# A change to a kernel

A Trainium2 kernel in raw Bass. Each change is traced through the code before it is run; then its result is given, and at the end why.

## The inputs

From the reference program:

~~~python
D_MODEL = 1024
BATCH = 1
SEQ = 512
DEPTH = 2
HEAD_DIM = 64
N_ATTN_HEADS = 8
N_IDX_HEADS = 4
IDX_DIM = 64
TOPK_MAX = 256
POOL_WINDOWS = (2, 4, 8, 16)
N_POOL_GROUPS = 4
POOL_GROUP_DIM = 64
N_MEM_HEADS = 4
N_MEM = 256
D_FF = 2816
Q_BLOCK = 128
EPS = 1e-6
ATTN_W = N_ATTN_HEADS * HEAD_DIM
POOL_W = N_POOL_GROUPS * POOL_GROUP_DIM
MEM_W = N_MEM_HEADS * HEAD_DIM
D_MIX = ATTN_W + POOL_W + MEM_W
IN_SIZES = (ATTN_W, ATTN_W, ATTN_W, N_IDX_HEADS * IDX_DIM, IDX_DIM, N_IDX_HEADS, POOL_W, MEM_W)
IN_OFFSETS = tuple(sum(IN_SIZES[:i + 1]) for i in range(len(IN_SIZES) - 1))
D_IN = sum(IN_SIZES)
kernel_name = "hybrid_dsa_pool_memory_macaron"
_drawn_inputs = setup_inputs
def setup_inputs(seed: int = 0) -> dict:
    key = jax.random.key(seed)
    ks = jax.random.split(key, 24)
    f32 = jnp.float32
    def nrm(k, shape, fan_in):
        return jax.random.normal(k, shape, f32) * (fan_in ** -0.5)
    def gain(k, shape):
        return 1.0 + 0.02 * jax.random.normal(k, shape, f32)
    return {
        "x": jax.random.normal(ks[0], (BATCH, SEQ, D_MODEL), f32),
        "mem": jax.random.normal(ks[1], (BATCH, N_MEM, D_MODEL), f32),
        "ffn1_norm": gain(ks[2], (DEPTH, D_MODEL)),
        "ffn1_gate": nrm(ks[3], (DEPTH, D_MODEL, D_FF), D_MODEL),
        "ffn1_up": nrm(ks[4], (DEPTH, D_MODEL, D_FF), D_MODEL),
        "ffn1_down": nrm(ks[5], (DEPTH, D_FF, D_MODEL), D_FF),
        "mix_norm": gain(ks[6], (DEPTH, D_MODEL)),
        "mem_norm": gain(ks[7], (DEPTH, D_MODEL)),
        "w_in": nrm(ks[8], (DEPTH, D_MODEL, D_IN), D_MODEL),
        "q_norm": gain(ks[9], (DEPTH, HEAD_DIM)),
        "k_norm": gain(ks[10], (DEPTH, HEAD_DIM)),
        "w_pool": nrm(ks[11], (DEPTH, N_POOL_GROUPS, POOL_GROUP_DIM, POOL_GROUP_DIM), POOL_GROUP_DIM),
        "pool_scale": gain(ks[12], (DEPTH, POOL_W)),
        "w_mem_kv": nrm(ks[13], (DEPTH, D_MODEL, 2 * MEM_W), D_MODEL),
        "mq_norm": gain(ks[14], (DEPTH, HEAD_DIM)),
        "mk_norm": gain(ks[15], (DEPTH, HEAD_DIM)),
        "w_out": nrm(ks[16], (DEPTH, D_MIX, D_MODEL), D_MIX),
        "ffn2_norm": gain(ks[17], (DEPTH, D_MODEL)),
        "ffn2_gate": nrm(ks[18], (DEPTH, D_MODEL, D_FF), D_MODEL),
        "ffn2_up": nrm(ks[19], (DEPTH, D_MODEL, D_FF), D_MODEL),
        "ffn2_down": nrm(ks[20], (DEPTH, D_FF, D_MODEL), D_FF),
    }
def setup_inputs(seed=0):
    import zlib
    import numpy as np
    out = dict(_drawn_inputs(seed))
    spreads = {}
    factors = {'ffn1_norm': 3.304,
     'mix_norm': 2.688,
     'mem_norm': 8.0,
     'q_norm': 8.0,
     'k_norm': 8.0,
     'pool_scale': 4.439,
     'mq_norm': 8.0,
     'mk_norm': 8.0,
     'ffn2_norm': 4.679}
    for name, (base, spread) in spreads.items():
        noise = np.random.default_rng([zlib.crc32(name.encode()), seed]).standard_normal(out[name].shape)
        drawn = base * np.exp(spread * noise) if base else spread * noise
        out[name] = __import__('jax').numpy.asarray(drawn.astype(out[name].dtype))
    for name, factor in factors.items():
        out[name] = (out[name] * factor).astype(out[name].dtype)
    return out
~~~

## The kernel

This version passes the check below. Parts that the changes do not touch are left out, as marked.

~~~python
import concourse.bass as bass
from concourse import mybir
P = 128
D = 1024
T = 512
LAYERS = 2
HD = 64
HEADS = 8
IDX_HEADS = 4
MEM_HEADS = 4
MEM = 256
FF = 2816
# ... lines 13 to 18 left out
FC = FF // P
# ... lines 20 to 32 left out
CLASSIC = 4
FAST = FC - CLASSIC
# ... lines 35 to 53 left out
C_ID = 0
C_ONES = C_ID + P
# ... lines 56 to 62 left out
ROOT_ROW = HD + IDX_HEADS
# ... lines 64 to 85 left out
def build(nc, x_t, mem_t, weights, pool_w, params, consts, out):
# ... lines 87 to 113 left out
    par = new("par", LAYERS * PARAMS)
# ... lines 115 to 143 left out
    negmax, rowsum, rinv, rq = (
        place(name, UNITS, small + i * UNITS * 4)
        for i, name in enumerate(("negmax", "rowsum", "rinv", "rq")))
# ... lines 147 to 177 left out
    bank = [nc.alloc_psum_tensor(f"bank{i}", [P, 512], f32) for i in range(8)]
# ... lines 179 to 181 left out
    def con(at, n=1, parts=P):
        return const[0:parts, at:at + n]
# ... lines 184 to 296 left out
    def unit(n):
        s, h = divmod(n, UNITS_PER_TILE)
# ... lines 299 to 301 left out
    def group_end(g):
        s, is_mem = divmod(g, 2)
        return s * UNITS_PER_TILE + (UNITS_PER_TILE if is_mem else HEADS)
    group_after = {group_end(g): g for g in range(2 * TT)}
# ... lines 306 to 328 left out
    def raw_loaded(eng, l, e, s, up):
        n = FFN_BASE[e] + 2 * CLASSIC + up
        if isinstance(s, int):
# ... lines 332 to 336 left out
    def half_of(t, par, n=HALF):
# ... lines 338 to 358 left out
    def group_start(g):
        return group_end(g) - (MEM_HEADS if g % 2 else HEADS)
# ... lines 361 to 371 left out
    with nc.Block() as block:
        @block.sync
        def _(sp):
# ... lines 375 to 390 left out
            def refill(l, n, i=0):
# ... lines 392 to 394 left out
                elif is_fast(n):
                    e = 0 if n < FFN_SLOTS else 1
                    s, up = divmod(n - FFN_BASE[e] - 2 * CLASSIC, 2)
                    sp.wait_ge(a22_lo_ready if up else s_sum_ready[4],
                               2 * i + ((l * 2 + e) * FAST + s + 1))
# ... lines 400 to 402 left out
            def refills(l, first, last):
                n = (last - first) // RING
                with sp.Fori(0, n) as i:
# ... lines 406 to 423 left out
        def _(pool):
# ... lines 425 to 435 left out
            def pooling(l):
                wait_apart(pool, proj_ready, l * PROJ + PROJ)
                for i in range(2):
# ... lines 439 to 444 left out
                    if i == 0:
                        shifted_sum(HD, wb, wa, 2)
                    else:
                        shifted_sum(0, wb, wa, 2)
                        shifted_sum(0, wa, wb, 4)
                        shifted_sum(HD, wb, wa, 8)
                    for half, w in enumerate((wa, wb)):
                        p = slice(half * HD, (half + 1) * HD)
# ... lines 453 to 470 left out
            def rests(l, first, last):
                n = (last - first) // RING
                with pool.Fori(0, n) as i:
# ... lines 474 to 477 left out
            def ffn(l, e):
# ... lines 479 to 483 left out
                def rest_sum(i, s):
                    pool.wait_ge(s_hi_ready[i], s + (q * FAST + 1))
# ... lines 486 to 495 left out
                with pool.Fori(1, FAST - 1) as s:
# ... lines 497 to 500 left out
                rest_sum(3, FAST - 1)
                rest(l, base + 2 * FC)
                rest_sum(4, FAST - 1)
# ... lines 504 to 527 left out
        def _(pe):
            def lo_ready_of(l, n, off=0):
                if l * SLOTS + n < BEGUN and isinstance(off, int):
# ... lines 531 to 533 left out
            def mm(out_, lhsT, rhs, start=True, stop=True):
                return nc.tensor.matmul(out_, lhsT, rhs, start=start, stop=stop, skip_group_check=True)
            def passes(out_, w, act, start, stop):
                (whi, wlo), (ahi, alo) = w, act
                mm(out_, whi, ahi, start, False)
                mm(out_, whi, alo, False, False)
                return mm(out_, wlo, ahi, False, stop)
# ... lines 541 to 545 left out
            def project_first(l, ph, n):
                def with_hi(i, k, part):
                    mm(bank[i][:, :], weight(place_of(l, n + i), k * P)[part], chunk(h_hi, k),
# ... lines 549 to 572 left out
                for i in range(2):
                    for k in range(DC):
                        if i == 0:
                            pe.wait_ge(lo_ready, (l * 3 + ph) * DC + (k + 1))
                        last = mm(bank[i][:, :], weight(place_of(l, n + i), k * P)[0], chunk(h_lo, k),
# ... lines 578 to 585 left out
            def token_sums(l, ph):
                pe.wait_ge(consts_loaded, 16)
                pe.wait_ge(ssq_ready, l * 3 + (ph + 1))
                mm(bank[4][:, :], con(C_ONES, P),
# ... lines 590 to 597 left out
            def ffn(l, e):
# ... lines 599 to 606 left out
                def at(s):
                    return s + (q * FAST + 1)
# ... lines 609 to 625 left out
                def period(s, par):
                    first = isinstance(s, int) and s == 0
                    early = isinstance(s, int) and s < 2
                    pe.wait_ge(g_lo_ready, at(s))
                    if first:
                        pe.wait_ge(rms_ready, l * 3 + (ph + 1))
                    elif early:
                        pe.wait_ge(gu_free, (q + 1) * CLASSIC + 1)
                    else:
                        pe.wait_ge(silu0_ready, at(s - 2))
                    product(1, a_bank(par), "b11", par, True, True, first)
                    pe.wait_ge(s_lo_ready[2], at(s))
                    if not early:
                        pe.wait_ge(up0_ready, at(s - 2))
                    product(6, bank[5 + par][:, 0:HALF], "t2", par, True, True, first)
                    if not first:
                        finish_up0(s - 1, 1 - par, isinstance(s, int) and s == 1)
                        if not (isinstance(s, int) and s == 1):
                            finish_gate1(s - 1, 1 - par)
                    pe.wait_ge(base_ready, at(s))
                    product(2, a_bank(par), "b21", par, False, True, first)
                    def begin_gate1():
                        pe.wait_ge(s_lo_ready[1], at(s))
                        if not early:
                            pe.wait_ge(gate1_ready, at(s - 2))
                        product(5, c_bank(par), "t1", par, True, True, first)
                    def finish_up1():
                        pe.wait_ge(s_lo_ready[3], at(s))
                        pe.wait_ge(part_ready, at(s))
                        product(7, bank[5 + par][:, 0:HALF], "t3", par, False, True, first)
                    if isinstance(s, int) and s == FAST - 1:
                        finish_up1()
                        begin_gate1()
                    else:
                        begin_gate1()
                        if isinstance(s, int) and s == 1:
                            finish_gate1(0, 1 - par, True)
                        finish_up1()
# ... lines 664 to 672 left out
                period(0, 0)
                period(1, 1)
                with pe.Fori(1, FAST // 2 - 1) as i:
                    period(i * 2, 0)
                    period(i * 2 + 1, 1)
                period(FAST - 2, 0)
                period(FAST - 1, 1)
                finish_up0(FAST - 1, 1)
                finish_gate1(FAST - 1, 1)
                pe.sem_inc(slot_done, 2 * FAST)
                down_at = ffn_at + 2 * FC
                def down(f, off, start=False, stop=False, **part):
                    if isinstance(f, int):
# ... lines 686 to 690 left out
                    pos = place_of(l, down_at + off + (f if isinstance(f, int) else 0))
                    accumulate(pos, a_lo[:, ds(fo, T)], a_hi[:, ds(fo, T)], start, stop, **part)
                pe.wait_ge(gu_free, (q + 1) * CLASSIC + 2)
                pe.wait_ge(gate1_ready, at(FAST - 2))
                down(0, 0, start=True, banks=(2, 3, 4, 5, 7))
                pe.wait_ge(silu0_ready, at(FAST - 1))
                down(0, 0, start=True, banks=(0,), at=5)
                pe.wait_ge(up0_ready, at(FAST - 1))
                down(0, 0, start=True, banks=(6,), at=6)
                pe.wait_ge(gate1_ready, at(FAST - 1))
                down(0, 0, start=True, banks=(1,), at=7)
                down(0, 1)
                with pe.Fori(0, (FC - 2) // RING - 1) as i:
# ... lines 704 to 707 left out
            def mix(l):
                def at(name, i=0):
                    return MIX_BASE[name] + i
                def heads_sum(g):
# ... lines 712 to 718 left out
                    for s in range(QT):
                        last = mm(bank[6][s * STRIP:(s + 1) * STRIP, :], con(C_SEL, STRIP),
                                  squares[s % MQT if g == 2 else s])
                    last.then_inc(zsum_done, 1)
                def root_columns(g):
# ... lines 724 to 726 left out
                    for i in range(TT):
                        last = nc.tensor.transpose(bank[7][:, i * P:(i + 1) * P],
                                                   hrms[g][:, i * P:(i + 1) * P], con(C_ID, P))
# ... lines 730 to 748 left out
                def dots(i):
                    if i >= 2:
                        pe.wait_ge(relu_ready, l * 12 + (i - 1) * IDX_HEADS)
                    for hp in range(0, IDX_HEADS, 2):
                        at_q = (hp // 2) * T + i * P
                        for part, (tq, tk) in enumerate(((idx_hi, idx_hi), (idx_hi, idx_lo),
                                                         (idx_lo, idx_hi))):
                            for half in range(2):
                                p = slice(half * HD, (half + 1) * HD)
                                last = mm(bank[hp + half][:, 0:(i + 1) * P], tq[p, at_q:at_q + P],
# ... lines 759 to 764 left out
                for i in range(TT):
                    last = nc.tensor.transpose(bank[3][:, i * P:(i + 1) * P], iw[:, i * P:(i + 1) * P],
                                               con(C_ID, P))
# ... lines 768 to 774 left out
                for i in range(MT):
                    last = mm(bank[2][:, i:i + 1], sq[:, i * P:(i + 1) * P], con(C_ONES, 1))
# ... lines 777 to 820 left out
                for part, hr in enumerate((hr_hi, hr_lo)):
                    for s in range(QT):
                        rows = slice(s * STRIP, (s + 1) * STRIP)
                        last = mm(bank[4 + s][:, :], spread[rows, :], hr[rows, :], part == 0, part == 1)
# ... lines 825 to 833 left out
                for c in range(MQT):
                    for i in range(MT):
                        last = nc.tensor.transpose(bank[4][:, c * MEM + i * P:c * MEM + (i + 1) * P],
                                                   mk_n[:, i * MEM + c * P:i * MEM + (c + 1) * P],
                                                   con(C_ID, P))
# ... lines 839 to 841 left out
                def pool_map(i):
# ... lines 843 to 848 left out
                    mm(bank[7 - i][:, :], chunk(wpool, i, P),
# ... lines 850 to 855 left out
                    for k in ks:
                        last = passes(bank[5][:, :], weight(place_of(l, n), k * P),
                                      pair(h_hi, h_lo, k * T), k == RAMP[0][0], k == RAMP[4][-1])
                    if ks == RAMP[4]:
                        last.then_inc(slot_done, 1)
                def out_chunk(k, banks=range(DC), done=0):
                    n, c = at("out", k), OUT_ORDER[k]
                    if done < ACC:
                        lo_ready_of(l, n)
                    accumulate(place_of(l, n), chunk(y_hi, c), chunk(y_lo, c), k == 0, k == DC - 1,
                               banks, done)
                def fill(b):
                    if b == 0:
                        pe.wait_ge(ypool_lo, (l + 1) * 2)
                    if b in (0, 1, 4):
                        pe.wait_ge(lm_ready, l * UNITS + (UNITS - 2 + (0, 1, 4).index(b)))
                    else:
                        pe.wait_ge(pt_ready[b % 2], (l + 1) * (UNITS // 2))
                    at_fill = FILL_ORDER.index(b)
                    out_chunk(0, [b], at_fill)
                    out_chunk(1, [b], at_fill)
                def logits(n):
                    i, h, is_mem, blocks = unit(n)
                    if n >= 2:
                        pe.wait_ge(lm_ready, l * UNITS + (n - 1))
                    if n == 2:
                        pe.wait_ge(mk_lo_ready, l + 1)
                    j = h // 2
                    if i == TT - 1:
                        pe.wait_ge(zlo_ready, l * ZT + ((2 * QT if is_mem else QT) + j + 1))
                    if is_mem:
                        keys = slice(j * MEM, (j + 1) * MEM)
                        (qh, ql), (kh, kl) = (zmq_hi[j], zmq_lo[j]), (zmk_hi[:, keys], zmk_lo[:, keys])
                    else:
                        (qh, ql), (kh, kl) = (zq_hi[j], zq_lo[j]), (zk_hi[j], zk_lo[j])
                    for part, (zq, zk) in enumerate(((qh, kh), (qh, kl), (ql, kh))):
                        for half in range(2):
                            p = slice(half * HD, (half + 1) * HD)
                            last = mm(logit_bank[(n + half) % 3][:, 0:blocks * P],
                                      zq[p, i * P:(i + 1) * P], zk[p, 0:blocks * P],
                                      part == 0, part == 2)
                            if part == 2:
                                last.then_inc(logit_done[half], 1)
                def transpose_p(n):
                    i, h, is_mem, blocks = unit(n)
                    pe.wait_ge(p_ready, l * UNITS + (n + 1))
                    if n >= 2:
                        pe.wait_ge(pt_ready[n % 2], l * (UNITS // 2) + n // 2)
                    for b in range(blocks):
                        last = nc.tensor.transpose(bank[2 + n % 2][:, b * P:(b + 1) * P],
                                                   prob[n % 4][:, b * P:(b + 1) * P], con(C_ID, P))
                    last.then_inc(ptp_done, 1)
                def times_v(n):
                    i, h, is_mem, blocks = unit(n)
                    for half in range(2):
                        pe.wait_ge(pt_ready[half], l * (UNITS // 2) + (n // 2 + 1))
                    g = 2 * (TT - 1 - i) + is_mem
                    if h == 0 and g >= 2:
                        pe.wait_ge(y_ready, l * 2 * TT + (g - 1))
                    if h == 0 and g > pools_after and is_mem:
                        pe.wait_ge(ypool_lo, (l + 1) * 2)
                    if g == 1 and h == 0:
                        pe.wait_ge(hrms_ready, (l + 1) * ROOT_GROUPS)
                    if n == 0:
                        pe.wait_ge(proj_ready, (l + 1) * PROJ)
                    j = h // 2
                    for b in range(blocks):
                        for half in range(2):
                            at_v = (h + half) * HD
                            val = kv[:, b * T + MEM + at_v:b * T + MEM + at_v + HD] if is_mem else \
                                v[:, b * T + at_v:b * T + at_v + HD]
                            last = mm(y_bank(g)[half * HD:(half + 1) * HD, j * P:(j + 1) * P], val,
                                      pt[(n + half) % 4][:, b * P:(b + 1) * P], b == 0, b == blocks - 1)
                            if b == blocks - 1:
                                last.then_inc(pv_done[half], 1)
                def spread_sums(g):
                    pe.wait_ge(rinv_ready, l * 2 * TT + (g + 1))
                    if g == 0:
                        pe.wait_ge(rq_ready, (l + 1) * 2)
                    if g >= 1:
                        pe.wait_ge(rt_ready, l * 2 * TT + g)
                    if g > pools_after:
                        pe.wait_ge(ypool_lo, l * 2 + 1)
                    for at_n in range(group_start(g), group_end(g)):
                        j, h = divmod(at_n - group_start(g), 2)
                        last = mm(bank[7][h * HD:(h + 1) * HD, j * P:(j + 1) * P],
                                  rinv[:, at_n:at_n + 1].broadcast_to([P, HD]), con(C_ID, P))
                    last.then_inc(rt_done, 1)
                for n in range(0, UNITS + LAG + 2, 2):
                    if n < UNITS:
                        logits(n)
                    if n in RAMP:
                        pool_part(RAMP[n])
                    if n in POOL_UNITS:
                        pool_map(POOL_UNITS.index(n))
                    if 0 <= n - LAG < UNITS:
                        transpose_p(n - LAG)
                        transpose_p(n - LAG + 1)
                    if n - 2 in group_after:
                        spread_sums(group_after[n - 2])
                    if 0 <= n - LAG - 2 < UNITS:
                        times_v(n - LAG - 2)
                    for b in FILL.get(n, ()):
                        fill(b)
                pe.wait_ge(yt_lo, l * 2 * TT + (2 * TT - 1))
                out_chunk(0, [5], len(FILL_ORDER))
                out_chunk(1, [5], len(FILL_ORDER))
                free = FILL_ORDER + [5]
                out_chunk(2, free)
                pe.wait_ge(yt_lo, (l + 1) * 2 * TT)
                for k in range(3):
                    out_chunk(k, [6, 7], len(free))
                for k in range(3, DC):
                    out_chunk(k)
            def warm(n):
                for _ in range(n):
                    mm(bank[7][:, :], a_hi[:, 0:P], a_hi[:, 0:T])
            pe.sem_inc(slot_done, RING)
            pe.wait_ge(zeros_ready, 1)
            warm(WARM_FIRST)
            for l in range(LAYERS):
                ffn(l, 0)
                mix(l)
                ffn(l, 1)
        @block.scalar
        def _(act):
            def prepare(l, ph, gain, last_slot):
                for j in range(DC):
                    act.wait_ge(x_new, (l * 3 + ph) * DC + (j + 1))
                    nc.scalar.activation(chunk(h_hi, j), chunk(x, j), ACT.Copy,
                                         scale=par[:, ds(l * PARAMS + (gain + j), 1)])\
                        .then_inc(hi_ready, 1)
                for half in range(2):
                    s = slice(half * 4 * T, (half + 1) * 4 * T)
                    nc.scalar.activation((sq if ph == 1 else ffn_sq)[:, s], x[:, s], ACT.Square)\
                        .then_inc(sq_ready, 1)
                round_ahead(l, last_slot)
            def root(l, ph):
                nc.scalar.preload_act_table(ACT.Sqrt)
                act.wait_ge(consts_loaded, 16)
                act.wait_ge(sum_done, l * 3 + (ph + 1))
                nc.scalar.activation(r[:, :], bank[4][:, :], ACT.Sqrt, bias=con(C_EPS),
                                     scale=1.0 / D).then_inc(rms_ready, 1)
            def round_ahead(l, n, off=0):
                pos = place_of(l, n + RING)
                s = slice(pos * SLOT, (pos + 1) * SLOT)
                act.wait_ge(slot_done, off + (l * SLOTS + n + RING + 1))
                act.wait_ge(w_loaded[pos], off * (16 // RING) + 16 * ((l * SLOTS + n + RING) // RING + 1))
                nc.scalar.activation(w_hi[:, s], raw[:, s], ACT.Copy).then_inc(w_hi_done, 1)
                nc.scalar.activation(w_lo[:, s], raw[:, s], ACT.Copy, scale=-1.0)\
                    .then_inc(w_neg_done, 1)
            def ffn(l, e):
                base, q = FFN_BASE[e], l * 2 + e
                prepare(l, 2 * e, (G_FFN1, G_FFN2)[e], base - 1)
                round_ahead(l, base)
                root(l, 2 * e)
                nc.scalar.preload_act_table(ACT.Silu)
                def classic_silu(f):
                    act.wait_ge(gate_ready, q * CLASSIC + f + 1)
                    g = chunk(t1, f % 2)
                    nc.scalar.activation(g, g, ACT.Silu).then_inc(silu_ready, 1)
                def op_round(name):
                    if name in t_sum:
                        act.wait_ge(t_sum_ready[name], q + 1)
                    else:
                        act.wait_ge(hn_ready, q * 2 + (1 if name == "b11" else 2))
                    nc.scalar.activation(wide(op_hi[name]), op_source[name], ACT.Copy)\
                        .then_inc(op_hi_ready[name], 1)
                def op_negate(name):
                    nc.scalar.activation(wide(op_lo[name]), op_source[name], ACT.Copy, scale=-1.0)\
                        .then_inc(op_neg_ready, 1)
                def at(s):
                    return s + (q * FAST + 1)
                def slot_over(n):
                    act.wait_ge(slot_done, l * SLOTS + base + n + (RING + 1))
                def free(i, s, n):
                    if isinstance(s, int) and s < 0:
# ... lines 1033 to 1035 left out
                def sum_hi(i, s, free_slot=None):
                    act.wait_ge(s_sum_ready[i], at(s))
                    product = {1: 5, 2: 6, 3: 7, 4: 3}[i]
                    if not (i == 4 and isinstance(s, int) and s == 0):
# ... lines 1040 to 1042 left out
                def a22_hi(s, par):
                    raw_loaded(act, l, e, s if isinstance(s, int) else (s, par), 1)
# ... lines 1045 to 1047 left out
                def gate_hi(s, par):
                    raw_loaded(act, l, e, s if isinstance(s, int) else (s, par), 0)
# ... lines 1050 to 1054 left out
                def silu0(s, par):
                    act.wait_ge(prod_done[2], at(s))
                    if not (isinstance(s, int) and s < 2):
# ... lines 1058 to 1064 left out
                def base_copy(s, par):
                    act.wait_ge(prod_done[1], at(s))
                    if not (isinstance(s, int) and s < 2):
# ... lines 1068 to 1070 left out
                def round_down(i):
# ... lines 1072 to 1075 left out
                    product, at_s = ((2, FAST - 2), (2, FAST - 1), (5, FAST - 1), (4, FAST - 1))[i]
# ... lines 1077 to 1080 left out
                def split_hi(f):
                    if isinstance(f, int) and f < CLASSIC:
                        act.wait_ge(prod_ready, (q + 1) * CLASSIC)
                        act.wait_ge(prod_done[1], at(FAST - 1))
                    else:
                        act.wait_ge(zf_ready, f + (q * FAST + 1 - CLASSIC))
# ... lines 1087 to 1115 left out
                def period(s, par):
                    sum_hi(3, s)
                    silu0(s - 1, 1 - par)
                    base_copy(s, par)
                    if not (isinstance(s, int) and s + 1 >= FAST):
                        sum_hi(2, s + 1)
                    else:
                        split_hi(0)
                    a22_hi(s, par)
                    if isinstance(s, int) and s + 1 >= FAST:
                        split_hi(1)
                    sum_hi(4, s)
                    silu1(s - 1, 1 - par)
                    if isinstance(s, int) and s + 2 >= FAST:
                        round_down(s + 2 - FAST)
                    else:
                        gate_hi(s + 2, par)
                    if isinstance(s, int) and s + 1 >= FAST:
                        silu0(s, par)
                        round_down(2)
                    else:
                        sum_hi(1, s + 1)
                period(1, 1)
                with act.Fori(1, FAST // 2 - 1) as i:
                    period(i * 2, 0)
                    period(i * 2 + 1, 1)
                period(FAST - 2, 0)
                period(FAST - 1, 1)
                silu1(FAST - 1, 1)
# ... lines 1145 to 1149 left out
                with act.Fori(0, rounds) as i:
# ... lines 1151 to 1158 left out
            def mix(l):
# ... lines 1160 to 1181 left out
                for i in range(1, TT):
                    for h in range(IDX_HEADS):
# ... lines 1184 to 1186 left out
                        nc.scalar.activation(chunk(t2, n % 2, T, (i + 1) * P), bank[h][:, 0:(i + 1) * P],
                                             ACT.Relu, scale=HD ** -0.5 * IDX_HEADS ** -0.5)\
                            .then_inc(relu_ready, 1)
                        n += 1
                nc.scalar.activation(spread[:, :], con(C_SPREAD, P), ACT.Copy).then_inc(spread_ready, 1)
# ... lines 1192 to 1194 left out
                nc.scalar.activation(rmem_col[:, :], bank[2][:, 0:MT], ACT.Sqrt, bias=con(C_EPS),
# ... lines 1196 to 1208 left out
                def head_root(g):
                    act.wait_ge(zsum_done, l * ROOT_GROUPS + (g + 1))
                    nc.scalar.activation(hrms[g][:, :], bank[6][:, :], ACT.Sqrt, bias=con(C_EPS),
                                         scale=1.0 / HD).then_inc(hrms_ready, 1)
# ... lines 1213 to 1233 left out
                nc.scalar.activation(mk_rms[:, :], mk_rms[:, :], ACT.Sqrt, bias=con(C_EPS),
                                     scale=1.0 / HD).then_inc(mk_rms_ready, 1)
# ... lines 1236 to 1263 left out
                def copy_rt(g):
# ... lines 1265 to 1267 left out
                    c = (group_end(g) - group_start(g)) // 2 * P
# ... lines 1269 to 1306 left out
        def _(dve):
# ... lines 1308 to 1340 left out
            def ffn(l, e):
# ... lines 1342 to 1346 left out
                def at(s):
                    return s + (q * FAST + 1)
# ... lines 1349 to 1358 left out
                def gated_up(f):
                    dve.wait_ge(gu_free, q * CLASSIC + f + 3)
                    dve.wait_ge(silu_ready, q * CLASSIC + f + 1)
                    V.tensor_tensor(out=chunk(zf, f), in0=chunk(t1, f % 2), in1=chunk(t2, f % 2),
                                    op=ALU.mult).then_inc(prod_ready, 1)
# ... lines 1364 to 1406 left out
                def weight_sum(i, s, par):
                    if not (isinstance(s, int) and s == 0):
                        dve.wait_ge(s_lo_ready[i], at(s - 1))
                    elif q:
                        dve.wait_ge(s_lo_ready[i], q * FAST)
                    if i == 1:
                        raw_loaded(dve, l, e, s if isinstance(s, int) else (s, par), 1)
                        a, b, op = raw_up(l, e, par, 0), raw_up(l, e, par, 1), ALU.add
                    elif i == 2:
                        raw_loaded(dve, l, e, s if isinstance(s, int) else (s, par), 0)
# ... lines 1417 to 1426 left out
                    dve.wait_ge(s_hi_ready[i], at(s))
                    product = {1: 5, 2: 6, 3: 7, 4: 3}[i]
                    V.tensor_tensor(out=fast_weight(l, e, product, 0, True), in0=s_sum[i - 1][:, :],
                                    in1=fast_weight(l, e, product, 0, False).bitcast(f32),
                                    op=ALU.subtract).then_inc(s_lo_ready[i], 1)
                def z_half(s, half):
                    return zf[:, ds(s * T + (CLASSIC * T + half * HALF), HALF)]
                def up1_begin(s, par):
                    dve.wait_ge(prod_done[7], at(s))
                    dve.wait_ge(base_ready, at(s))
                    V.tensor_tensor(out=z_half(s, 1), in0=bank[5 + par][:, 0:HALF],
                                    in1=half_of(base_p, par), op=ALU.add).then_inc(up1_part, 1)
                def up1_end(s, par):
                    dve.wait_ge(prod_done[5], at(s))
                    dve.wait_ge(up1_part, at(s))
                    V.tensor_tensor(out=z_half(s, 1), in0=c_bank(par), in1=z_half(s, 1),
                                    op=ALU.add).then_inc(up1_ready, 1)
                def up0_end(s, par):
                    dve.wait_ge(prod_done[4], at(s))
                    V.tensor_tensor(out=z_half(s, 0), in0=bank[5 + par][:, 0:HALF],
                                    in1=half_of(base_p, par), op=ALU.add).then_inc(up0_ready, 1)
                def gate1_begin(s, par):
                    dve.wait_ge(prod_done[6], at(s))
                    dve.wait_ge(base_ready, at(s))
                    V.tensor_tensor(out=half_of(part_u, par), in0=bank[5 + par][:, 0:HALF],
                                    in1=half_of(base_p, par), op=ALU.add).then_inc(part_ready, 1)
                def gate1_end(s, par):
                    dve.wait_ge(prod_done[3], at(s))
                    dve.wait_ge(part_ready, at(s))
                    V.tensor_tensor(out=gated[:, par * T + HALF:(par + 1) * T],
                                    in0=c_bank(par), in1=half_of(part_u, par),
                                    op=ALU.add).then_inc(gate1_ready, 1)
                def z_end(s, par):
                    dve.wait_ge(silu0_ready, at(s))
                    dve.wait_ge(silu1_ready, at(s))
                    dve.wait_ge(up1_ready, at(s))
                    dve.wait_ge(up0_ready, at(s))
                    zt = zf[:, ds(s * T + CLASSIC * T, T)]
                    V.tensor_tensor(out=zt, in0=gated[:, par * T:(par + 1) * T], in1=zt,
                                    op=ALU.mult).then_inc(zf_ready, 1)
                gate_out(0)
                up_out(0)
                normalize(0)
                gate_out(1)
                token_sum("t1")
                up_out(1)
                normalize(1)
                op_rest("b11")
                token_sum("t2")
                gated_up(0)
                gate_rest(0, 0)
                op_rest("t2")
                op_rest("b21")
                token_sum("t3")
                gate_out(2)
                up_out(2)
                weight_sum(1, 0, 0)
                weight_sum(2, 0, 0)
                token_sum("t4")
                gated_up(1)
                gate_rest(1, 1)
                op_rest("t3")
                weight_sum(3, 0, 0)
                weight_sum(4, 0, 0)
                sum_rest(2, 0)
                sum_rest(1, 0)
                gated_up(2)
                gate_out(3)
                sum_rest(3, 0)
                weight_sum(1, 1, 1)
                weight_sum(2, 1, 1)
                gate1_begin(0, 0)
                sum_rest(4, 0)
                a22_rest(0, 0)
                sum_rest(2, 1)
                op_rest("t4")
                up1_begin(0, 0)
                up1_end(0, 0)
                weight_sum(3, 1, 1)
                up_out(3)
                weight_sum(4, 1, 1)
                def period(s, par):
                    more = not (isinstance(s, int) and s + 1 >= FAST)
                    if not (isinstance(s, int) and s == 1):
                        up1_begin(s - 1, 1 - par)
                        up1_end(s - 1, 1 - par)
                    if more:
                        gate_rest(s + 1, 1 - par)
                        weight_sum(1, s + 1, 1 - par)
                    gate1_begin(s, par)
                    if more:
                        weight_sum(2, s + 1, 1 - par)
                    else:
                        split_lo(0)
                    up0_end(s - 1, 1 - par)
                    if more:
                        weight_sum(3, s + 1, 1 - par)
                    a22_rest(s, par)
                    if not more:
                        split_lo(1)
                    gate1_end(s - 1, 1 - par)
                    z_end(s - 1, 1 - par)
                    if more:
                        weight_sum(4, s + 1, 1 - par)
                def tail(s, par):
                    up1_begin(s, par)
                    up1_end(s, par)
                    up0_end(s, par)
                    gate1_end(s, par)
                    z_end(s, par)
                period(1, 1)
                gated_up(3)
                with dve.Fori(1, FAST // 2 - 1) as i:
                    period(i * 2, 0)
                    period(i * 2 + 1, 1)
                period(FAST - 2, 0)
                period(FAST - 1, 1)
                tail(FAST - 1, 1)
                with dve.Fori(2, FC) as f:
                    split_lo(f)
                update(l, ph, ACC_BASE[2 * e] + ACC * (FC - 1), FFN_BASE[e] + FFN_SLOTS, 0.5)
            def mix(l):
                prepare(l, 1, G_MIX)
                invert(l, 1)
                V.tensor_tensor(out=gain_qk[:, :], in0=par[:, ds(l * PARAMS + G_Q, 2)],
                                in1=par[:, ds(l * PARAMS + G_K, 2)], op=ALU.mult).then_inc(gain_ready, 1)
                def evacuate(j, slot, out_, in_, rr):
                    dve.wait_ge(slot_done, l * SLOTS + (RING + slot + 1))
                    V.tensor_tensor(out=out_, in0=in_, in1=rr, op=ALU.mult).then_inc(proj_ready, 1)
                for j in range(2):
                    evacuate(j, MIX_BASE["iq"] + j, chunk(idx, j), bank[j][:, :], r[:, :])
                dve.wait_ge(slot_done, l * SLOTS + (RING + MIX_BASE["ik"] + 1))
                for half in range(2):
                    p = slice(half * HD, (half + 1) * HD)
                    last = V.tensor_tensor(out=chunk(idx, 2)[p, :], in0=bank[2][0:HD, :],
                                           in1=r[0:HD, :], op=ALU.mult)
                last.then_inc(proj_ready, 1)
                V.scalar_tensor_tensor(out=iw[:, :], in0=bank[2][:, :], scalar=con(C_ID + ROOT_ROW),
                                       in1=r[:, :], op0=ALU.add, op1=ALU.mult).then_inc(proj_ready, 1)
                for j in range(3):
                    dve.wait_ge(idx_hi_ready, l * 3 + (j + 1))
                    V.tensor_tensor(out=chunk(idx_lo, j), in0=chunk(idx, j),
                                    in1=chunk(idx_hi, j).bitcast(f32),
                                    op=ALU.subtract).then_inc(idx_lo_ready, 1)
                dve.wait_ge(cols_done, l + 1)
                turned = bank[3][:, :].rearrange("p (i c) -> p i c", c=P)[:, :, HD:ROOT_ROW + 1]
                V.tensor_copy(cols[:, :].rearrange("p (i c) -> p i c", i=TT), turned)\
                    .then_inc(cols_ready, 1)
                dve.wait_ge(cols_ready, l + 1)
                dve.wait_ge(msq_ready, l + 1)
                for half in (4 * MEM, 2 * MEM):
                    link(l, V.tensor_tensor(out=sq[:, 0:half], in0=sq[:, 0:half],
                                            in1=sq[:, half:2 * half], op=ALU.add))
                V.tensor_tensor(out=sq[:, 0:MEM], in0=sq[:, 0:MEM], in1=sq[:, MEM:2 * MEM],
                                op=ALU.add).then_inc(mssq_ready, 1)
                n = 0
                for i in range(1, TT):
                    s = score[:, score_at[i]:score_at[i] + (i + 1) * P]
                    for h in range(IDX_HEADS):
                        dve.wait_ge(relu_ready, l * 12 + (n + 1))
                        c = i * (IDX_HEADS + 1) + h
                        before = con(C_CAUSAL + T - (i + 1) * P, (i + 1) * P) if h == 0 else s
                        V.scalar_tensor_tensor(out=s, in0=chunk(t2, n % 2, T, (i + 1) * P),
                                               scalar=cols[:, c:c + 1], in1=before, op0=ALU.mult,
                                               op1=ALU.add).then_inc(acc_score, 1)
                        n += 1
                        wait_apart(dve, acc_score, l * 12 + n)
                dve.wait_ge(m_hi_ready, (l + 1) * DC)
                for j in range(DC):
                    s = slice(j * MEM, (j + 1) * MEM)
                    last = V.scalar_tensor_tensor(out=m_lo[:, s], in0=mem[:, s],
                                                  scalar=par[:, ds(l * PARAMS + (G_MEM + j), 1)],
                                                  in1=m_hi[:, s].bitcast(f32), op0=ALU.mult,
                                                  op1=ALU.subtract)
                last.then_inc(m_lo_ready, 1)
                def take_largest(before):
                    tiles = [(score[:, score_at[i]:score_at[i] + (i + 1) * P],
                              top8[:, 8 * i:8 * (i + 1)]) for i in range(TT - 1, 0, -1)]
                    for k, (s, top) in enumerate(tiles):
                        wait_apart(dve, dve_chain, before + (k - len(tiles) + 1))
                        V.max(top, s).then_inc(dve_chain, 1)
                    for k, (s, top) in enumerate(tiles):
                        wait_apart(dve, dve_chain, before + (k + 1))
                        V.match_replace(s, top, s, TAKEN).then_inc(dve_chain, 1)
                with dve.Fori(0, FIRST_ROUNDS) as q:
                    take_largest(l * DVE_CHAIN + q * ROUND_CHAIN + links[0])
                links[0] += ROUND_CHAIN * FIRST_ROUNDS
                dve.wait_ge(mrms_ready, l + 1)
                V.reciprocal(rmem_col[:, :], rmem_col[:, :]).then_inc(rmem_ready, 1)
                def rounds(n):
                    for _ in range(n):
                        take_largest(l * DVE_CHAIN + links[0])
                        links[0] += ROUND_CHAIN
                def evacuate_z(j):
                    name, i = ("aq", "ak", "mq")[j // QT], j % QT
                    evacuate(4 + j, MIX_BASE[name] + i, chunk(z, j), bank[j % 4][:, :], r[:, :])
                def inverse_columns(g):
# ... lines 1624 to 1631 left out
                    link(l, V.tensor_scalar(to, rms, -HD ** 0.5, None, ALU.mult))
# ... lines 1633 to 1649 left out
                V.tensor_reduce(mk_rms[:, :], mk_sq[:, :].rearrange("p (g d) -> p g d", d=HD),
# ... lines 1651 to 1654 left out
                for i in range(MT):
                    s = slice(i * MEM_HEADS, (i + 1) * MEM_HEADS)
                    last = V.tensor_tensor(
                        out=mk_n[:, i * MEM:(i + 1) * MEM].rearrange("p (h d) -> p h d", d=HD),
                        in0=kv[:, i * T:i * T + MEM].rearrange("p (h d) -> p h d", d=HD),
                        in1=mk_rms[:, s].unsqueeze(2).broadcast_to([P, MEM_HEADS, HD]), op=ALU.mult)
# ... lines 1661 to 1685 left out
                def mask_and_max(n):
                    i, h, is_mem, blocks = unit(n)
                    if is_mem:
                        bias = con(C_CAUSAL, MEM)
                    elif i == 0:
                        bias = con(C_CAUSAL + T - P, P)
# ... lines 1692 to 1707 left out
                def invert_sums(g):
                    units = slice(group_start(g), group_end(g))
                    dve.wait_ge(p_ready, l * UNITS + group_end(g))
                    V.reciprocal(rinv[:, units], rowsum[:, units]).then_inc(rinv_ready, 1)
                def over_sums(g):
                    for half in range(2):
                        dve.wait_ge(pv_done[half], l * (UNITS // 2) + group_end(g) // 2)
# ... lines 1715 to 1717 left out
                    c = (group_end(g) - group_start(g)) // 2 * P
# ... lines 1719 to 1767 left out
def _constants():
# ... lines 1769 to 1771 left out
    c[:, C_ID:C_ID + P] = np.eye(P)
    c[:, C_ONES:C_ONES + P] = 1
    c[:, C_CAUSAL + T - P:C_CAUSAL + T] = np.where(p[None, :] <= p[:, None], 0, NEG)
    for half in range(2):
        c[half * HD:(half + 1) * HD, C_SEL + half] = 1
        for s in range(QT):
            c[s * STRIP + half, C_SPREAD + half * HD:C_SPREAD + (half + 1) * HD] = 1
    for i in range(2):
        for half in range(2):
            w = WINDOWS[2 * i + half]
            s = slice(half * HD, (half + 1) * HD)
# ... lines 1783 to 1807 left out
def kernel(**inputs):
# ... lines 1809 to 1816 left out
    for l in range(LAYERS):
# ... lines 1818 to 1822 left out
        for g in range(4):
            i, half = divmod(g, 2)
            pool_w[l, half * HD:(half + 1) * HD, i * P + half * HD:i * P + (half + 1) * HD] = a["w_pool"][l, g]
# ... lines 1826 to 1842 left out
    got = res.results[0]["out_t"].reshape(P, DC, T).transpose(2, 1, 0).reshape(1, T, D)
    return np.ascontiguousarray(got)
~~~

## The check

Each version is built for the chip and then run in the instruction-level simulator with its race detector on. The run must end, and the outputs must be finite and agree with the reference within bounds. A version can fail by a data race, a semaphore race, a deadlock, NaN or inf, wrong values, a read of memory that it has not written, or a refusal by the build. The simulator fills memory that was never written with NaN and refuses most reads of bytes that still belong to an earlier tile.

## Change 1, to the kernel above

~~~diff
--- before.py
+++ after.py
@@ -936,10 +936,10 @@
                         pe.wait_ge(rt_ready, l * 2 * TT + g)
                     if g > pools_after:
                         pe.wait_ge(ypool_lo, l * 2 + 1)
-                    for at_n in range(group_start(g), group_end(g)):
-                        j, h = divmod(at_n - group_start(g), 2)
-                        last = mm(bank[7][h * HD:(h + 1) * HD, j * P:(j + 1) * P],
-                                  rinv[:, at_n:at_n + 1].broadcast_to([P, HD]), con(C_ID, P))
+                    for j in range((group_end(g) - group_start(g)) // 2):
+                        at_n = group_start(g) + 2 * j
+                        columns = rinv[:, at_n:at_n + 2].unsqueeze(2).broadcast_to([P, 2, HD])
+                        last = nc.tensor.transpose(bank[7][:, j * P:(j + 1) * P], columns, con(C_ID, P))
                     last.then_inc(rt_done, 1)
                 for n in range(0, UNITS + LAG + 2, 2):
                     if n < UNITS:
~~~

### Trace

1. The diff has one hunk, in `spread_sums(g)` on the tensor queue. The old loop issued one `mm` per unit, into `bank[7][h * HD:(h + 1) * HD, j * P:(j + 1) * P]`, from a `[P, HD]` broadcast of one `rinv` column against `con(C_ID, P)`. The new loop issues one `nc.tensor.transpose` per pair of units, into `bank[7][:, j * P:(j + 1) * P]`, from `columns`, a `[P, 2, HD]` view of two `rinv` columns. `last.then_inc(rt_done, 1)` and all the waits stay.

2. Loop counts by hand. `group_start(g)` is `group_end(g) - (MEM_HEADS if g % 2 else HEADS)`. `UNITS_PER_TILE` is on an omitted line; `unit` and `group_end` give 8 attention heads plus 4 memory heads, so 12.
   - g=0: units 0..7, so j runs 0..3 with at_n = 0, 2, 4, 6.
   - g=1: units 8..11, so j runs 0..1 with at_n = 8, 10.
   - g=4, a middle group: units 24..31, at_n = 24..30.
   - g=7, the last: units 44..47, at_n = 44, 46, and the slice 46:48 ends at UNITS = 48.
   
   Both counts are even, so no unit is dropped and no slice crosses a group. The old `divmod` gave the same j, with h = 0 for at_n and h = 1 for at_n + 1.

3. Values. Old: out[m, n] = sum over k of rinv[k, at_n] * I[k, n] = rinv[n, at_n], for m in that half. New: the free index of `columns` is h * 64 + d, and `in.T @ identity` gives out[h * 64 + d, n] = rinv[n, at_n + h]. Partitions 0..63 hold the even unit and 64..127 the odd one, as before. With j=1 in g=0, columns 128..255 get units 2 and 3. A transposed `[P, 2, HD]` with the opposite nesting would interleave the halves, but `unsqueeze(2)` puts the repeated dim innermost, so the halves are contiguous.

4. Is the operand legal? Dim 0 of `columns` is the 128 partitions with the tensor's own row step. The later dims are [1, 2] and [0, 64], both steps inside a partition, so the Trainium skill's SBUF rule that partitions come only from dim 0 is kept. It holds 2 * 64 = 128 stationary columns, the array's width. The old operand already had a step of 0 in a stationary read. Whether the builder's transpose helper takes a three-dim input against a two-dim output is not shown by any printed line: the printed transposes (`prob`, `iw`, `mk_n`, `hrms`) all take two-dim slices. That is a remaining doubt, not a fault seen.

5. Dtype and bank size. `rinv` is placed with a size of `UNITS * 4` bytes, hence 4-byte elements, and it is the DVE output of `V.reciprocal`. `con(C_ID, P)` is the identity used by other transposes, into the same kind of f32 bank, for example `nc.tensor.transpose(bank[7][:, i * P:(i + 1) * P], hrms[g]..., con(C_ID, P))`. The page on PSUM says that a transpose writes the input dtype uncast, which here is 4 bytes, so the two-byte pairing trouble does not arise. Four blocks of 128 columns are 2 KiB, exactly the bank.

6. Could clearing of written-bits hurt another group? Each old `mm` had the default `start=True` and cleared the bank's bits in two quadrants; the two of a pair covered all four. The transpose covers the four quadrants at once. Nothing in `spread_sums` accumulates, and `out_chunk` on banks 6 and 7 comes after the loop over n, starting at `k == 0`. Data already written in columns of earlier j is not cleared, since only bits are.

7. Ordering of the reads. Both columns of a pair are in the group, and `pe.wait_ge(rinv_ready, l * 2 * TT + (g + 1))` follows `V.reciprocal(rinv[:, units], ...)` over the full group. For g=0, l=0 the wait is for 1; for g=7, l=1 it is for 16. No column is read before its increment. The next reciprocal writes other columns.

8. Ordering of the writes. The union of bank 7 bytes is unchanged: all 128 partitions, columns 0..511 or 0..255. The `rt_ready` wait for g >= 1 guards against the previous copy out by `copy_rt`; g=0 keeps `rq_ready`; g > `pools_after` keeps the `ypool_lo` wait. `copy_rt`'s body is partly left out, but its width `c = (group_end(g) - group_start(g)) // 2 * P` is 512 or 256, matching 4 or 2 blocks.

9. Semaphore. `last` is now the transpose at j=3 or j=1, still one increment per group. The tensor page says that matmuls complete in program order, so this increment covers the earlier blocks. Eight per layer, as before.

10. Weighing. Indices, values, bits, waits and increments all agree with the old form. The riskiest new access is the three-dim broadcast `columns` as the transposed operand; its reads are closed by the `rinv_ready` wait and its layout by `unsqueeze(2).broadcast_to([P, 2, HD])`. Only a shape check inside the builder could refuse it. The forecast is a pass, with a refusal by the build as the leading alternative.

Verdict before the run: it passes the check (chance of passing: 82 in 100).

### Result

The version was refused by the build.

~~~text
AssertionError: matmul: the stationary operand (lhsT) lowers to [[48, 128], [1, 2], [0, 64]], which must be a [K, M] pattern with exactly one free dimension (got 3 dims including the partition dim); slice or rearrange lhsT so its free dims merge (the compiler back end: "RHS AP can only have one free dimension")
  line 527, in build: @block.tensor
  line 978, in _: mix(l)
  line 955, in mix: spread_sums(group_after[n - 2])
  line 942, in spread_sums: last = nc.tensor.transpose(bank[7][:, j * P:(j + 1) * P], columns, con(C_ID, P))
~~~

## Why change 1 failed

Another version passed the same check. Against the failing version:

~~~diff
--- before.py
+++ after.py
@@ -936,10 +936,10 @@
                         pe.wait_ge(rt_ready, l * 2 * TT + g)
                     if g > pools_after:
                         pe.wait_ge(ypool_lo, l * 2 + 1)
-                    for j in range((group_end(g) - group_start(g)) // 2):
-                        at_n = group_start(g) + 2 * j
-                        columns = rinv[:, at_n:at_n + 2].unsqueeze(2).broadcast_to([P, 2, HD])
-                        last = nc.tensor.transpose(bank[7][:, j * P:(j + 1) * P], columns, con(C_ID, P))
+                    for at_n in range(group_start(g), group_end(g)):
+                        j, h = divmod(at_n - group_start(g), 2)
+                        last = mm(bank[7][h * HD:(h + 1) * HD, j * P:(j + 1) * P],
+                                  rinv[:, at_n:at_n + 1].broadcast_to([P, HD]), con(C_ID, P))
                     last.then_inc(rt_done, 1)
                 for n in range(0, UNITS + LAG + 2, 2):
                     if n < UNITS:
@@ -1507,7 +1507,7 @@
                 weight_sum(4, 1, 1)
                 def period(s, par):
                     more = not (isinstance(s, int) and s + 1 >= FAST)
-                    if not (isinstance(s, int) and s == 1):
+                    if not (isinstance(s, int) and s <= 2):
                         up1_begin(s - 1, 1 - par)
                         up1_end(s - 1, 1 - par)
                     if more:
@@ -1525,7 +1525,12 @@
                     if not more:
                         split_lo(1)
                     gate1_end(s - 1, 1 - par)
+                    if isinstance(s, int) and s == 1:
+                        gated_up(3)
                     z_end(s - 1, 1 - par)
+                    if isinstance(s, int) and s == 1:
+                        up1_begin(1, par)
+                        up1_end(1, par)
                     if more:
                         weight_sum(4, s + 1, 1 - par)
                 def tail(s, par):
@@ -1535,8 +1540,9 @@
                     gate1_end(s, par)
                     z_end(s, par)
                 period(1, 1)
-                gated_up(3)
-                with dve.Fori(1, FAST // 2 - 1) as i:
+                period(2, 0)
+                period(3, 1)
+                with dve.Fori(2, FAST // 2 - 1) as i:
                     period(i * 2, 0)
                     period(i * 2 + 1, 1)
                 period(FAST - 2, 0)
~~~

The fault is the operand `columns = rinv[:, at_n:at_n + 2].unsqueeze(2).broadcast_to([P, 2, HD])`, passed as the data of `nc.tensor.transpose`. By the message, the transpose is checked as a matmul and `columns` takes the stationary place (lhsT). It lowers to `[[48, 128], [1, 2], [0, 64]]`: 128 partitions with a row of 48 elements, then two columns at step 1, then 64 repeats at step 0. Two free dims that each count more than one merge into one only when the outer step equals the inner step times the inner count. Here that product is 0 * 64 = 0 while the outer step is 1, so three dims remain and the builder asserts. The deciding rule, a `[K, M]` pattern with exactly one free dimension, comes from the message.

The first hunk of the repair removes the fault. It goes back to one `mm` per unit with `rinv[:, at_n:at_n + 1].broadcast_to([P, HD])`, whose free part has 64 elements at step 0, a single dimension. That cures the illegal operand and does not merely silence the check.

On a chip. The build refuses this version, so no program exists and nothing reaches a chip.

The trace in hindsight. Step 4 went wrong. It asked "Is the operand legal?" and closed on the SBUF partition rule, the width of 128 columns and the remark that the old operand "already had a step of 0 in a stationary read". The old read had that step as its only free dimension; the new one adds a dimension that cannot merge. The step noted that every printed transpose takes a two-dim slice, yet called the rest "not a fault seen" and placed the doubt in a three-dim input against a two-dim output, which is not what was refused. The steps 1 and 0 were written down there, and multiplying 0 by 64 would have shown that the dims do not merge. The printed pages do not state the limit of one free dimension, so step 4 had the shape but not the rule.

Step 10 repeated the error: `unsqueeze(2).broadcast_to([P, 2, HD])` closes the layout of the result, not the legality of the operand. The counts, waits and half-by-half values of steps 2, 3, 7 and 9 agree with the code.

To carry over. When a change gives a matmul or transpose a broadcast or rearranged stationary operand, write its free dims as step and count and check that they merge into one; a step-0 repeat inside a step-1 dim that counts more than one never does.
